# A change to a kernel

A Trainium2 kernel in raw Bass. Each change is traced through the code before it is run; then its result is given, and at the end why.

## The inputs

From the reference program:

~~~python
D_MODEL = 1024
BATCH = 1
SEQ = 512
DEPTH = 1
MEM_LEN = 256
ROPE_THETA = 10000.0
EPS = 1e-6
Q_BLOCK = 128
DSA_HEADS = 8
DSA_HEAD_DIM = 64
IDX_HEADS = 8
IDX_DIM = 64
TOPK_MAX = 256
MLA_HEADS = 8
MLA_NOPE = 64
MLA_ROPE = 32
MLA_QK = MLA_NOPE + MLA_ROPE
MLA_V = 64
MLA_Q_RANK = 256
MLA_KV_RANK = 128
MEM_HEADS = 4
MEM_HEAD_DIM = 64
N_GROUPS = 4
EXPERTS_PER_GROUP = 4
N_EXPERTS = N_GROUPS * EXPERTS_PER_GROUP
TOPK_IN_GROUP = 2
D_EXPERT = 256
DSA_WIDTH = DSA_HEADS * DSA_HEAD_DIM
MLA_WIDTH = MLA_HEADS * MLA_V
IN_SIZES = (DSA_WIDTH, DSA_HEAD_DIM, DSA_HEAD_DIM, IDX_HEADS * IDX_DIM, IDX_DIM, IDX_HEADS,
            MLA_Q_RANK, MLA_KV_RANK, MLA_ROPE, D_MODEL, D_MODEL)
IN_OFFSETS = tuple(int(v) for v in np.cumsum(IN_SIZES)[:-1])
N_IN = int(sum(IN_SIZES))
DEPTH_2 = 2
HEAD_DIM = 64
ROPE_DIM = HEAD_DIM // 4
ROPE_THETA_2 = 500000.0
FOX_HEADS = D_MODEL // (2 * HEAD_DIM)
NSA_HEADS = D_MODEL // (2 * HEAD_DIM)
NSA_KV_GROUPS = 2
CMP_BLOCK = 32
def setup_inputs(seed=0):
    out = dict(first_inputs(seed))
    for name, value in second_inputs(seed + 1).items():
        if name != "x":
            out[name + "_2"] = value
    return out
def setup_inputs(seed=0):
    import zlib
    import numpy as np
    out = dict(_drawn_inputs(seed))
    spreads = {}
    factors = {'dsa_q_norm_g': 8.0,
     'dsa_k_norm_g': 5.503,
     'mla_cq_norm_g': 7.129,
     'mla_ckv_norm_g': 7.236,
     'mla_q_norm_g': 8.0,
     'mla_k_norm_g': 7.876,
     'mem_x_norm_g': 5.473,
     'mem_q_norm_g': 7.843,
     'mem_k_norm_g': 8.0,
     'ev_cmp_pos_k_2': 200.0,
     'ev_cmp_pos_v_2': 78.064,
     'od_lambda_2': 8.0,
     'od_subln_g_2': 200.0,
     'moe_norm_g': 7.529,
     'moe_expert_bias': 8.0,
     'sandwich_g_2': 3.141,
     'mem_norm_g_2': 20.501}
    for name, (base, spread) in spreads.items():
        noise = np.random.default_rng([zlib.crc32(name.encode()), seed]).standard_normal(out[name].shape)
        drawn = base * np.exp(spread * noise) if base else spread * noise
        out[name] = __import__('jax').numpy.asarray(drawn.astype(out[name].dtype))
    for name, factor in factors.items():
        out[name] = (out[name] * factor).astype(out[name].dtype)
    return out
~~~

## The kernel

This version passes the check below. Parts that the changes do not touch are left out, as marked.

~~~python
import math
from collections import deque
from contextlib import ExitStack
import numpy as np
import concourse.bass as bass
import concourse.mybir as mybir
from concourse.alu_op_type import AluOpType as ALU
F32 = mybir.dt.float32
F32R = mybir.dt.float32r
I32 = mybir.dt.int32
ACT = mybir.ActivationFunctionType
AX = mybir.AxisListType.X
T = 512
NQ = 4
# ... lines 15 to 20 left out
NCMP = 31
# ... lines 22 to 25 left out
NBLK = 7
# ... lines 27 to 40 left out
def column(*parts):
    out = np.zeros((128, 1), np.float32)
    at = 0
    for p in parts:
        if isinstance(p, int):
            at += p
            continue
        out[at:at + len(p), 0] = p
        at += len(p)
    return out
SMALL = [
    ("g_attn", 8, lambda a: chunked(a["attn_norm_g"][0])),
    ("g_q", 1, lambda a: column(a["dsa_q_norm_g"][0], a["dsa_q_norm_g"][0])),
    ("g_k", 1, lambda a: column(a["dsa_k_norm_g"][0], a["dsa_k_norm_g"][0])),
    ("g_cq", 2, lambda a: chunked(a["mla_cq_norm_g"][0])),
    ("g_ckv", 1, lambda a: chunked(a["mla_ckv_norm_g"][0])),
# ... lines 57 to 63 stand in the diff
    ("g_memk", 1, lambda a: column(a["mem_k_norm_g"][0], a["mem_k_norm_g"][0])),
    ("g_moe", 8, lambda a: chunked(a["moe_norm_g"][0])),
    ("w_router", 160, lambda a: np.concatenate([a["moe_w_group"][0], a["moe_w_expert"][0]], axis=1)
        .reshape(8, 128, 20).transpose(1, 0, 2).reshape(128, 160)),
    ("e_bias", 16, lambda a: np.broadcast_to(a["moe_expert_bias"][0], (128, 16))),
# ... lines 69 to 90 left out
def shape_constants():
    ident = np.eye(128, dtype=np.float32)
# ... lines 93 to 97 left out
    tri = np.zeros((128, 512), np.float32)
# ... lines 99 to 106 left out
    inv = np.zeros((128, 3), np.float32)
    inv[:, 0] = np.tile(f64, 4)
    f32 = freqs(10000.0, 16)
    inv[:, 1] = np.tile(f32, 8)
    f16 = freqs(500000.0, 8)
    for h0 in (0, 64):
        inv[h0:h0 + 16, 2] = np.tile(f16, 2)
# ... lines 114 to 138 left out
class Plan:
# ... lines 140 to 142 left out
        self.at, self.slot, self.tile = {}, {}, {}
# ... lines 144 to 156 left out
        slots, before = rotation_of([HALVES_X if self.routed[m] else HALVES for m in halves])
        self.half = dict(zip(halves, slots))
        self.before = {m: None if b is None else halves[b] for m, b in zip(halves, before)}
# ... lines 160 to 165 left out
    def reachable(self, n, m):
        half, raw = self.before.get(n), self.raw_before[n]
# ... lines 168 to 171 left out
    users, slots, before = {}, [], []
# ... lines 173 to 178 left out
class Side:
# ... lines 180 to 185 left out
    def done(self, *key):
        if not key:
            self.steps += 1
            key = ("step", self.name, self.steps)
        name = f"{key[0]}_{self.name}"
        self.count[name] = self.count.get(name, 0) + 1
        self.plan.at[key] = (name, self.count[name])
        self.last = key
        return self.plan.sem(name), 1
    def landing(self, name, *key):
        self.count[name] = self.count.get(name, 0) + 16
        self.plan.at[key] = (name, self.count[name])
        self.last = key
        return self.plan.sem(name), 16
# ... lines 200 to 202 left out
    def wait_ge(self, *key):
        key = key or self.last
        if key not in self.plan.at:
            assert self.plan.dry, key
            return
        name, value = self.plan.at[key]
        if value > self.seen.get(name, 0):
            self.seen[name] = value
            self.e.wait_ge(self.plan.sem(name), value)
    def take(self, pool, *key):
        i, after = self.pools[pool].popleft()
        for k in after:
            self.wait_ge(*k)
        self.plan.slot[key] = i
        return i
    def give(self, pool, key, *after):
        self.pools[pool].append((self.plan.slot[key], after))
# ... lines 220 to 229 left out
def bc(ap, n):
# ... lines 231 to 233 left out
class Kernel:
    def __init__(self, nc, ctx, dram):
        self.nc, self.dram = nc, dram
        self.plan = Plan(nc, ctx)
        def sb(name, shape, dt=F32):
            return ctx.enter_context(nc.sbuf_tensor(name, shape, dt))
# ... lines 240 to 243 left out
        with ExitStack() as own:
            self.hl = own.enter_context(nc.sbuf_tensor("hl", [128, DC, T], F32R))
        self.S_l = sb("S_l", [128, DC, T])
        self.raw = sb("raw", [128, RAW, 1024])
        self.wh = sb("wh", [128, HALVES, 1024], F32R)
        self.wl = sb("wl", [128, HALVES, 1024], F32R)
        with ExitStack() as own:
            self.act = own.enter_context(nc.sbuf_tensor("act", [128, 32, T], F32R))
            self.Y = own.enter_context(nc.sbuf_tensor("Y", [128, DC, T], F32))
            self.wr = own.enter_context(nc.sbuf_tensor("wr", [128, 2, 160], F32R))
        with ExitStack() as own:
            def ob(name, shape, dt=F32):
                return own.enter_context(nc.sbuf_tensor(name, shape, dt))
# ... lines 257 to 266 left out
        self.area = sb("area", [128, 24, T])
        self.S = sb("Sb", [128, 2, NQ, T])
        self.PT = sb("PT", [128, NQ, T])
        self.PTf = self.PT[:, :, :].rearrange("p a b -> p (a b)")
        self.O = sb("O", [128, NQ, T])
        self.sel = sb("sel", [128, 3, T])
        self.tab = sb("tab", [128, 4, T])
        self.ta = sb("ta", [128, NTA, T])
        self.td = sb("td", [128, NTD, T])
# ... lines 276 to 280 left out
        self.stat = sb("stat", [128, NSA + NSD, 32])
        self.mis = sb("mis", [128, 512])
        self.banks = [ctx.enter_context(nc.psum_tensor(f"ps{i}", [128, T], F32))[:, :] for i in range(8)]
        self.ACC = self.banks[NBANK]
        self.ident, self.ones, self.blk = self.cs("ident"), self.cs("ones"), self.cs("blk")
        self.eps = self.cs("eps")
    def sm(self, name, j=0, n=1, rows=slice(0, 128)):
        a = SMALL_AT[name][0] + j
        return self.small[rows, a:a + n]
    def cs(self, name, j=0, n=None, rows=slice(0, 128)):
        a, w = CONST_AT[name]
        return self.const[rows, a + j:a + j + (w - j if n is None else n)]
# ... lines 293 to 299 left out
    def bank(self, *key):
        return self.banks[self.plan.slot.get(key, 0)]
    def tan(self, *key):
        return self.ta[:, self.plan.slot.get(key, 0), :]
    def tdn(self, *key):
        return self.td[:, self.plan.slot.get(key, 0), :]
    def st_a(self, *key):
        return self.stat[:, self.plan.slot.get(key, 0), :]
# ... lines 308 to 313 left out
    def tri(self, i):
        return self.cs("tri", 384 - 128 * i, 128 * (i + 1))
def weights_sp(K, me):
    plan, at, group = K.plan, 0, {}
# ... lines 318 to 338 left out
        me.e.dma_start(K.raw_tile(m), src).then_inc(*me.landing(f"raw{plan.at_raw[m]}", "raw", m))
        yield
def ahead(K, me, key=None):
    if key in K.plan.tile or key is None:
# ... lines 343 to 350 left out
        raw, (hi, lo) = K.raw_tile(m), K.halves(m)
# ... lines 352 to 377 left out
    end = b + 1
# ... lines 379 to 385 left out
def linear(K, me, key, name, layer, columns, src, m=128, n=T, row0=0, after=None):
    bank = K.banks[me.take("ps", *key)]
    for k, (hi, lo, ready) in enumerate(src):
        b = block(K, me, lo is not None, (name, layer, row0 + 128 * k, columns))
        tile, c = b // 8, slice(b % 8 * 128, b % 8 * 128 + m)
        last, end = k == len(src) - 1, padded(K, b) and not K.plan.dry
        for r in ready:
            me.wait_ge(*r)
        if lo is None:
            me.wait_ge("raw", tile)
            mm = me.e.matmul(bank[0:m, 0:n], raw_of(K, tile)[:, c], hi, start=k == 0, stop=last)
        else:
# ... lines 398 to 402 left out
            mm = me.e.matmul(bank[0:m, 0:n], wl[:, c], hi, start=False, stop=last)
# ... lines 404 to 415 left out
def linear_group(K, me, specs, src, norm=None):
    banks = [K.banks[me.take("ps", *key)] for key, *_ in specs]
    for k, (hi, lo, ready) in enumerate(src):
        first, last = k == 0, k == len(src) - 1
# ... lines 420 to 423 left out
        for bank, (key, name, layer, columns, m) in zip(banks, specs):
# ... lines 425 to 443 left out
def column_sums(K, me, acc, sq, key, first, last, rows=128, ncol=T, nh=1):
# ... lines 445 to 447 left out
        mm = me.e.matmul(acc[:, nh * i:nh * i + nh], sq[0:rows, 128 * i:128 * i + 128], rhs, start=first and i == 0,
                         stop=last and i == nt - 1)
    mm.then_inc(*me.done(*key))
def spread_root(K, me, key, s, inv, after, rows=128, ncol=T, nh=1):
    bank = K.banks[me.take("ps", *key)]
# ... lines 453 to 478 left out
        me.e.tensor_tensor(s, s, K.tan("sq", st, k), ALU.add).then_inc(*me.done("sqa", st, k))
# ... lines 480 to 492 left out
def root_act(K, me, st, acc, summed, width, ncol=T, nh=1):
# ... lines 494 to 498 left out
def root_dve(K, me, st, ncol=T, nh=1):
# ... lines 500 to 535 left out
    me.e.tensor_copy(K.R[:, :], K.bank("bc", st)).then_inc(*me.done("R", st))
# ... lines 537 to 543 left out
def rotate_pe(K, me, st, n, xn, rows, rmat):
    bank = K.banks[me.take("ps", "rot", st, n)]
    me.wait_ge("xh", st, n)
    me.e.matmul(bank[0:rows, :], K.cs(rmat, 0, rows, slice(0, rows)), xn, start=True, stop=True).then_inc(
        *me.done("rot", st, n))
    me.give("ps", ("rot", st, n), ("u", st, n))
def rotate_dve(K, me, st, n, dst, rows, tb, war):
    me.wait_ge("rot", st, n)
    me.wait_ge("tab", tb)
    for k in war:
        me.wait_ge(*k)
    me.e.tensor_tensor(dst, K.bank("rot", st, n)[0:rows, :], K.tab[0:rows, tb % 4 + 1, :], ALU.mult).then_inc(
        *me.done("u", st, n))
def rotate_pool(K, me, st, n, dst, xn, rows, tb):
    me.wait_ge("rot", st, n)
    me.wait_ge("tab", tb)
    me.e.tensor_tensor(xn, xn, K.tab[0:rows, tb % 4, :], ALU.mult).then_inc(*me.done("cosine", st, n))
    me.wait_ge("u", st, n)
    me.wait_ge("cosine", st, n)
    me.e.tensor_tensor(dst, dst, xn, ALU.add).then_inc(*me.done("tok", st, n))
def item(cols_, dst, rows=128, norm=None, rope=None, m=128, **kw):
    return dict(cols=cols_, dst=dst, rows=rows, norm=norm, rope=rope, m=m, **kw)
def heads_pe(K, me, st, weight, src, items, norm, group, done=False, values=None):
# ... lines 567 to 610 left out
def heads_act(K, me, st, items, norm, group, done=False):
# ... lines 612 to 634 left out
def scaled_var_dve(K, me, st, acc, norm, width, nh=1):
# ... lines 636 to 646 left out
def scaled_root_act(K, me, st, nh=1, late=None):
# ... lines 648 to 656 left out
def heads_dve(K, me, st, items, norm, group, done=False, values=None):
# ... lines 658 to 691 left out
                me.e.tensor_tensor(dst, src[0:rows, :], K.R[0:rows, :], ALU.mult).then_inc(*me.done("xh", st, n))
# ... lines 693 to 712 left out
    bank = K.banks[me.take("ps", "turn", st, n)]
# ... lines 714 to 718 left out
def values_pe(K, me, st, items, ntile=NQ, ticks=0):
# ... lines 720 to 723 left out
            linear(K, me, ("L", st, step), it["weight"], it.get("layer", 0), it["cols"], it["src"], it["m"], 128 * ntile,
                   after=[("vc", st, step)])
# ... lines 726 to 733 left out
    me.e.activation(K.ta[0:m, i, 0:128 * ntile], K.bank("L", st, n)[0:m, 0:128 * ntile], ACT.Copy).then_inc(
        *me.done("vc", st, n))
    me.give("ta", ("vc", st, n), ("turn", st, n))
def values_act(K, me, st, items, ntile=NQ, ticks=0):
# ... lines 738 to 745 left out
def values_out_dve(K, me, st, items, n, ntile, norm=None):
    m = items[n]["m"]
    dst, src = items[n]["dst"], by_tile(K.bank("turn", st, n)[:, 0:m * ntile], ntile)
# ... lines 749 to 753 left out
        me.e.tensor_tensor(dst, src, bc(K.rt[:, :], m), ALU.mult).then_inc(*me.done("val", st, n))
    else:
        me.e.tensor_copy(dst, src).then_inc(*me.done("val", st, n))
def values_dve(K, me, st, items, ntile=NQ, ticks=0, norm=None):
# ... lines 758 to 765 left out
def values_pool(K, me, st, items, ticks=0):
# ... lines 767 to 779 left out
        at = 256 * h if it["causal"] and g == 1 else 0
# ... lines 781 to 808 left out
    at = 0
# ... lines 810 to 822 left out
        at = 1024 * h + 512 * pk
    elif h == 0:
        at = (0, 512, 896)[pk]
    elif pk == 0:
        at = 1280
# ... lines 828 to 830 left out
def products_pe(K, me, a, p, pair):
# ... lines 832 to 836 left out
    for i, h in score_order(it):
# ... lines 838 to 841 left out
        for m, (l, r) in enumerate(mats):
            mm = me.e.matmul(K.bank("S", a, p, h, g)[:, c], l, r, start=m == 0, stop=m == len(mats) - 1)
# ... lines 844 to 860 left out
def values_products_pe(K, me, a, p, pair):
    it = pair[0]
    bank = K.ACC
# ... lines 864 to 868 left out
    for j in range(it["nkey"]):
        i0 = j if it["causal"] else 0
        pk, c0 = pack_of(it, j)
        for h in range(2):
            me.wait_ge("PT", a, p, h, pk)
            mm = me.e.matmul(bank[64 * h:64 * h + 64, 128 * i0:T], pair[h]["v"](j),
                             turned_at(K, a, it, p, h, pk)[:, c0:c0 + T - 128 * i0], start=j == 0, stop=j == it["nkey"] - 1)
    mm.then_inc(*me.done("pv", a, p))
def sums_spread_pe(K, me, a, p):
    bank = K.banks[me.take("ps", "rb", a, p)]
    r = K.st_d("sd", a, p)[:, 24:32]
    me.wait_ge("rsum", a, p)
    for i in range(NQ):
        for h in range(2):
            mm = me.e.matmul(bank[64 * h:64 * h + 64, 128 * i:128 * i + 128],
# ... lines 884 to 886 left out
def turned_copy(K, me, a, p, it, h, free):
    for pk, w in enumerate(pack_sizes(it)):
        if me.name == ("dve" if pk % 2 else "act"):
# ... lines 890 to 892 left out
            dst, src = turned_at(K, a, it, p, h, pk), K.bank("T", a, p, h, pk)[:, 0:w]
# ... lines 894 to 922 left out
        me.e.scalar_tensor_tensor(batch_of(s[:, 8:16], it, b), batch_of(s[:, 0:8], it, b), -1.0, batch_of(it["late"], it, b),
                                  ALU.mult, ALU.mult).then_inc(*me.done("nm", a, p, b))
        return
    me.e.tensor_scalar(batch_of(s[:, 8:16], it, b), batch_of(s[:, 0:8], it, b), -it["scale"], 1e28, ALU.mult,
                       ALU.min).then_inc(*me.done("nm", a, p, b))
def exp_act(K, me, a, p, it, b, first):
    s = K.st_d("sd", a, p)
    for h in range(2):
        for i in batches(it)[b]:
            w = it["width"](i)
            g, c = score_at(it, i, h)
            dst, n = probs(K, a, p, h, i)[:, 0:w], 4 * h + i
# ... lines 935 to 937 left out
            me.e.activation(dst, dst if it["mask"] else K.bank("S", a, p, h, g)[:, c], ACT.Exp, bias=s[:, 8 + n:9 + n],
                            scale=it["late"][:, n:n + 1] if "late" in it else it["scale"],
# ... lines 940 to 963 left out
def attention_pe(K, me, a, items, ticks=0):
# ... lines 965 to 979 left out
def attention_act(K, me, a, items, first=(), pt_first=(), ticks=0):
    pairs = pairs_of(items)
    for step in range(len(pairs) + 2):
        p = step - 1
        if step > 1:
            scales_act(K, me, a, p - 1, pairs[p - 1][0])
        me.tick(ticks)
        if 0 <= p < len(pairs):
            for h in range(2):
                turned_copy(K, me, a, p, pairs[p][0], h, pt_free(a, p, pt_first))
        for b in range(2):
            if step < len(pairs):
                exp_act(K, me, a, step, pairs[step][0], b, first)
        me.tick(ticks)
    me.alias("end", "act", a)
def attention_dve(K, me, a, items, first=(), pt_first=(), ticks=0):
    pairs = pairs_of(items)
    for step in range(len(pairs) + 2):
        p = step - 1
        if step < len(pairs):
            me.take("sd", "sd", a, step)
        if 0 <= p < len(pairs) and not K.second[a]:
            for h in range(2):
                turned_copy(K, me, a, p, pairs[p][0], h, pt_free(a, p, pt_first))
        if step < len(pairs):
            max_dve(K, me, a, step, pairs[step][0], 0, first)
        if step > 1:
            out_dve(K, me, a, p - 1, pairs[p - 1][0])
        if step < len(pairs):
            max_dve(K, me, a, step, pairs[step][0], 1, first)
        me.tick(ticks)
        if 0 <= p < len(pairs):
            if K.second[a]:
                for h in range(2):
                    turned_copy(K, me, a, p, pairs[p][0], h, pt_free(a, p, pt_first))
            sums_dve(K, me, a, p, pairs[p])
        me.tick(ticks)
    me.alias("end", "dve", a)
def scales_act(K, me, a, p, it):
# ... lines 1019 to 1022 left out
    me.e.activation(whole_at(K, it), K.bank("rb", a, p), ACT.Copy).then_inc(*me.done("rbs", a, p))
# ... lines 1024 to 1036 left out
    K.o_last[c] = key
def causal(q, k, scale, v, tok, v_tok, c, mask=None, add=False, extra=None, **kw):
    def mats(i):
        out = [(q[:, 128 * i:128 * i + 128], k[:, 0:128 * (i + 1)])]
        return out + (extra(i) if extra else [])
    return dict(mats=mats, width=lambda i: 128 * (i + 1), mask=mask, scale=scale, nkey=NQ, causal=True, v=v, tok=tok,
                v_tok=v_tok, c=c, add=add, **kw)
def whole_out(K, me, st, at, ready, war):
    for c in range(4):
        if me.name == ("pool" if c % 2 else "dve"):
# ... lines 1047 to 1049 left out
            me.e.tensor_copy(K.area[:, at + c, :], K.O[:, c, :]).then_inc(*me.done("whole", st, c))
def halves_of(K, me, st, c, hi, lo, src, ready, war, eng):
    if me.name == "act":
# ... lines 1053 to 1055 left out
        me.e.activation(hi, src, ACT.Copy).then_inc(*me.done("hi", st, c))
# ... lines 1057 to 1066 left out
def angle_table(K, me, tb, j, pos, scratch, free, war=()):
# ... lines 1068 to 1071 left out
    if me.name == "dve":
# ... lines 1073 to 1077 left out
        me.e.tensor_scalar(ang, posf, K.cs("inv", j, 1), None, ALU.mult).then_inc(*me.done("ang", tb))
# ... lines 1079 to 1081 left out
    for odd in range(2):
        r = turns[odd % len(turns)]
        if me.name == "dve":
# ... lines 1085 to 1091 left out
            if odd and len(turns) == 1:
                me.wait_ge("sine", tb, 0)
# ... lines 1094 to 1100 left out
        if me.name == "act":
# ... lines 1102 to 1104 left out
            me.e.activation(K.tab[:, tb % 4 + odd, :], r, ACT.Sin).then_inc(*me.done("sine", tb, odd))
# ... lines 1106 to 1108 left out
def select_dve(K, me):
    for step in range(16):
        for i in range(1, NQ):
            acc, top = K.sel[:, i - 1, 0:128 * (i + 1)], K.mis[:, 64 + 8 * i:72 + 8 * i]
            me.wait_ge("score", i)
# ... lines 1114 to 1120 left out
        acc = K.sel[:, i - 1, 0:128 * (i + 1)]
        me.wait_ge("picked", 15, i)
        me.e.tensor_scalar(acc, acc, -2e38, NEG, ALU.is_ge, ALU.mult).then_inc(*me.done("mask", i))
        yield
def idle_steps(n):
# ... lines 1126 to 1131 stand in the diff
def head_sums(K, me, acc, sq, key, column, ones, first=False, last=False, rows=slice(0, 128)):
    for i in range(NQ):
        mm = me.e.matmul(column(acc, i), sq[rows, 128 * i:128 * i + 128], ones, start=first and i == 0,
                         stop=last and i == NQ - 1)
    mm.then_inc(*me.done(*key))
def key_spread_pe(K, me, n):
# ... lines 1138 to 1154 stand in the diff
    pairs, fours = K.blk[:, 0:128:64], K.cs("blk4")
    for c in range(4):
        me.wait_ge("sq", "kn", c)
        head_sums(K, me, acc, K.tan("sq", "kn", c), ("ss", "kn", c), lambda acc, i: slot_columns(acc, i, c), pairs, last=c == 3)
    me.alias("ss", "mlak")
    me.give("ps", ("acc", "mlak"), ("var", "mlak"))
    for c in range(2):
        linear(K, me, ("L", "qn", c), "mla_w_uq", 0, K.c_qn[c], K.src_q, 128, after=[("qn", c)])
    acc_q = K.banks[me.take("ps", "acc", "mlaq")]
    for r in range(2):
        rotate_pe(K, me, "mlar", 1 + r, K.tdn("xh", "mlar", 1 + r), 128, "r32")
# ... lines 1166 to 1172 stand in the diff
            linear(K, me, ("L", "qn", c), "mla_w_uq", 0, K.c_qn[c], K.src_q, 128, after=[("qn", c)])
    for c in range(4):
        me.wait_ge("sq", "qn", c)
        head_sums(K, me, acc_q, K.tan("sq", "qn", c), ("ss", "qn", c), lambda acc, i: slot_columns(acc, i, c), pairs, last=c == 3)
    me.alias("ss", "mlaq")
    me.give("ps", ("acc", "mlaq"), ("var", "mlaq"))
def square_of(K, me, key, src, summed, rows=slice(0, 128)):
    i = me.take("ta", "sq", *key)
    me.e.activation(K.ta[rows, i, :], src, ACT.Square).then_inc(*me.done("sq", *key))
    me.give("ta", ("sq", *key), summed)
def heads_root_act(K, me, st, scale=1.0):
    i = me.take("sa", "stat", st)
    me.wait_ge("var", st)
# ... lines 1186 to 1239 stand in the diff
        gained(1 + r, K.bank("L", "qr", r), K.sm("g_mqr"))
    scaled_var_dve(K, me, "mlak", K.bank("acc", "mlak"), None, 96, 8)
    me.tick()
    s = K.st_a("stat", "mlak")
# ... lines 1244 to 1256 stand in the diff
    me.wait_ge("root", "mlaq")
    for r in range(2):
        late = K.late_mla[:, 16 * r:16 * r + 16].rearrange("p (b a i) -> p i a b", b=2, a=2)
        root = K.st_a("stat", "mlaq").rearrange("p (i r a b) -> p r i a b", i=NQ, r=2, a=2)[:, r]
# ... lines 1261 to 1272 stand in the diff
               item(cols(A_IK, A_IK + 64) * 2, a[:, 4, :], rope=("r64", 0))]
    K.i_idx += [item(cols(A_IQ + 128 * c, A_IQ + 128 * c + 128), a[:, c, :], rope=("r64", 0)) for c in range(4)]
    late = K.mis[:, 160:192]
    K.i_qa = [item(cols(A_Q + 128 * c, A_Q + 128 * c + 128), a[:, 20 + c, :], norm=(2, 64, K.sm("g_q")), rope=("r64", 0),
                   late=(late[:, 8 * c:8 * c + 8], 64 ** -0.5)) for c in range(4)]
    late_qa = late
    src_q = [(O[:, c, :], None, [("lat", c)]) for c in range(2)]
    src_kv = [(O[:, 2, :], None, [("lat", 2)])]
# ... lines 1281 to 1306 stand in the diff
    K.i_dv = [dict(weight="w_in", cols=cols(A_V, A_V + 64), src=K.h("n0"), m=64, dst=dv, war=war)]
    def dsa_mask(i):
        return K.tri(0) if i == 0 else K.sel[:, i - 1, 0:128 * (i + 1)]
    K.i_dsa = []
    for n in range(8):
        rows = slice(64 * (n % 2), 64 * (n % 2) + 64)
        K.i_dsa.append(causal(a[rows, 20 + n // 2, :], a[rows, 4, :], 64 ** -0.5, lambda j: dv[:, j, :],
                              [("tok", "qa", n // 2), ("tok", "ka", 0)], [("val", "dv", 0)], n // 2, dsa_mask,
                              late=late_qa[:, 8 * (n // 2):8 * (n // 2) + 8], late_tok=[("late", ("qa", n // 2))],
# ... lines 1316 to 1322 left out
def mixer_pe(K, me):
# ... lines 1324 to 1326 left out
    bank = K.banks[me.take("ps", "iw")]
    me.wait_ge("tok", "idx", 0)
# ... lines 1329 to 1332 left out
    for i in range(1, NQ):
        w = 128 * (i + 1)
        for n in range(8):
            rows = slice(64 * (n % 2), 64 * (n % 2) + 64)
            bank = K.banks[me.take("ps", "rel", i, n)]
            me.wait_ge("tok", "idx", 1)
            me.wait_ge("tok", "idx", 2 + n // 2)
# ... lines 1340 to 1345 left out
    for first, n, _, _ in lat_steps():
        acc = K.banks[me.take("ps", "acc", "lat", first)]
# ... lines 1348 to 1372 left out
def mixer_act(K, me):
    me.e.dma_start(K.const[:, 0:129], K.dram["d_const"][:, 0:129]).then_inc(*me.landing("const0", "const0"))
# ... lines 1375 to 1394 left out
    for first, n, width, _ in lat_steps():
# ... lines 1396 to 1402 left out
        me.wait_ge("bc", ("lat", first))
        me.e.activation(K.ta[:, i, :], K.bank("bc", ("lat", first)), ACT.Copy).then_inc(*me.done("rk", "lat", first))
        me.give("ta", ("rk", "lat", first), ("lat", first + n - 1))
    for _ in angle_table(K, me, 2, 1, None, angle_scratch(K), ()):
        pass
# ... lines 1408 to 1414 stand in the diff
    parts_of(K, me, "oa", 4, 0, lambda c: K.O[:, c, :], [("out", "dsa", c) for c in range(4)], [("end", "pe", "dsa")])
    parts_of(K, me, "ob", 4, 8, lambda c: K.area[:, 16 + c, :], [("whole", "ob", c) for c in range(4)],
             [("end", "pe", "dsa")])
    me.beside = angle_table(K, me, 4, 2, None, later_scratch(K), (), [("end", "pe", "dsa")])
    for step in range(2 * DC + 1):
# ... lines 1420 to 1425 left out
        if m >= 0:
# ... lines 1427 to 1429 left out
            me.e.activation(K.ta[:, i, :], K.tdn("scaled_gate", m), ACT.Sigmoid).then_inc(*me.done("sig", m))
# ... lines 1431 to 1436 left out
def mixer_dve(K, me):
# ... lines 1438 to 1451 left out
    for i in range(1, NQ):
        w = 128 * (i + 1)
        acc = K.sel[:, i - 1, 0:w]
# ... lines 1455 to 1464 left out
        me.e.tensor_tensor(acc, acc, K.tri(i), ALU.add).then_inc(*me.done("score", i))
    me.beside = select_dve(K, me)
# ... lines 1467 to 1470 left out
    for first, n, width, gain in lat_steps():
        scaled_var_dve(K, me, ("lat", first), K.bank("acc", "lat", first), "n0", width)
        root_dve(K, me, ("lat", first))
        for c in range(first, first + n):
            me.wait_ge("rk", "lat", first)
            me.wait_ge("ang", 2)
            me.e.scalar_tensor_tensor(K.O[:, c, :], K.bank("lat_", c), K.sm(gain, c - first), K.tan("rk", "lat", first),
                                      ALU.mult, ALU.mult).then_inc(*me.done("lat", c))
# ... lines 1479 to 1485 stand in the diff
    me.flush()
    attention_dve(K, me, "dsa", K.i_dsa, first=[("end", "pe", "mla_att")], pt_first=[("pv", "mla_att", 3)])
    parts_of(K, me, "oa", 4, 0, lambda c: K.O[:, c, :], [("out", "dsa", c) for c in range(4)], [("end", "pe", "dsa")])
    parts_of(K, me, "ob", 4, 8, lambda c: K.area[:, 16 + c, :], [("whole", "ob", c) for c in range(4)],
             [("end", "pe", "dsa")])
    free = [("end", "pe", "dsa")] + [(h, "oa", 1) for h in ("hi", "lo")]
    me.beside = angle_table(K, me, 4, 2, K.O[:, 0, :].bitcast(I32), later_scratch(K), free)
    for step in range(2 * DC + 1):
# ... lines 1494 to 1499 left out
        if m >= 0:
# ... lines 1501 to 1505 left out
            me.e.tensor_tensor(K.td[:, i, :], K.bank("gate", m), K.R[:, :], ALU.mult).then_inc(*me.done("scaled_gate", m))
# ... lines 1507 to 1516 left out
def mixer_pool(K, me):
    for k in range(DC):
        first_ahead(K, me, k)
# ... lines 1520 to 1526 stand in the diff
    for b in range(NBLK):
        me.e.dma_start(K.dram["d_xs"][128 * b:128 * b + 128, :], zeros).then_inc(*me.landing("zeros", "zeros", b))
    for c in range(3):
# ... lines 1530 to 1541 left out
    me.e.dma_start(K.O[:, 0, :].bitcast(I32), K.dram["d_pos"][:, 1, :]).then_inc(*me.landing("pos2", "pos", 4))
    for step in range(2 * DC + 1):
# ... lines 1544 to 1547 left out
        if m >= 0 and m % 2:
# ... lines 1549 to 1551 left out
            me.e.tensor_tensor(u, u, K.tan("sig", m), ALU.add).then_inc(*me.done("merged", m // 2))
# ... lines 1553 to 1560 left out
def residual_pe(K, me, v, name, layer, src, norm=None, side=None):
# ... lines 1562 to 1574 left out
def residual_act(K, me, v, norm, side=None):
# ... lines 1576 to 1589 left out
def residual_dve(K, me, v, before, norm, side=None):
# ... lines 1591 to 1609 left out
def residual_pool(K, me, v, norm, side=None):
# ... lines 1611 to 1621 left out
def sandwich_pe(K, me, v, name, layer, src, side=None):
# ... lines 1623 to 1632 left out
def sandwich_act(K, me, v, norm, side=None):
# ... lines 1634 to 1643 left out
def sandwich_dve(K, me, v, gain_j, before, norm, war=(), side=None):
    for step in range(DC + 1):
# ... lines 1646 to 1649 left out
        if step:
# ... lines 1651 to 1654 left out
            me.e.tensor_copy(K.Y[:, n, :], K.bank("sw", v, n)).then_inc(*me.done("y", v, n))
    add_normed_dve(K, me, v, gain_j, before, norm, side)
def sandwich_pool(K, me, v, before, norm, side=None):
# ... lines 1658 to 1696 left out
def add_normed_dve(K, me, v, gain_j, before, norm, side):
# ... lines 1698 to 1700 left out
    for n in range(DC + 1):
        memory_ahead(K, me, side, n)
        if n < DC:
            y = K.Y[:, n, :]
            me.wait_ge("bc", ("y", v))
            me.wait_ge(*K.y_last(v, n))
            me.e.scalar_tensor_tensor(y, y, K.sm("sand", gain_j + n), K.bank("bc", ("y", v)), ALU.mult, ALU.mult).then_inc(
# ... lines 1708 to 1715 left out
def add_x(K, me, v, n, before):
    if me.name == ("pool" if n % 2 else "dve"):
        me.wait_ge("ys", v, n)
        me.wait_ge(*before, n)
        me.e.tensor_tensor(K.xT[:, n, :], K.xT[:, n, :], K.Y[:, n, :], ALU.add).then_inc(*me.done("x", v, n))
# ... lines 1721 to 1848 left out
def memory_tables(K, s, norm):
    m, at = K.mem[s], K.mem[s]["at"]
    late = [K.mis[:, 192 + 8 * c:200 + 8 * c] for c in range(2)]
# ... lines 1852 to 2102 left out
    def bank(i):
        return K.bank("moe", i)
# ... lines 2105 to 2546 left out
def compressed_side(K, me):
    e, a = me.e, K.area
    for s, at, tok, pos_ in ((0, 4, ("tok", "nsa", 4), "pos_k"), (1, 5, ("tok", "nsa", 5), "pos_v")):
        for half in range(2):
            if me.name == "dve":
                X = block_half(K, s, half)
# ... lines 2553 to 3212 left out
def turned(x):
    return np.ascontiguousarray(x[0].T.reshape(DC, 128, -1).transpose(1, 0, 2))
# ... lines 3215 to 3246 left out
~~~

## The check

Each version is built for the chip and then run in the instruction-level simulator with its race detector on. The run must end, and the outputs must be finite and agree with the reference within bounds. A version can fail by a data race, a semaphore race, a deadlock, NaN or inf, wrong values, a read of memory that it has not written, or a refusal by the build. The simulator fills memory that was never written with NaN and refuses most reads of bytes that still belong to an earlier tile. The race detector takes semaphore waits and drains, with what follows from them, as order. Queue order serves between TensorE's matmuls and transposes, except in the row-tile case below; on another engine it does not order a compute instruction's write after an earlier compute instruction's read, whatever the distance. It also counts as data races, when nothing orders them, two engines on one PSUM bank and 32-partition quadrant, reads included; two matmuls from different row tiles of one tiling mode into one bank and quadrant; and two Pool instructions in which different Q7 cores both read or both write the same 16 partitions, the cores being counted from each operand's start partition. A wait on an engine's compute instruction covers its earlier compute instructions. Most reads of SBUF or PSUM bytes last written under another tensor's name are refused, padding included.

## Change 1, to the kernel above

~~~diff
--- before.py
+++ after.py
@@ -57,7 +57,7 @@
     ("g_mqn", 1, lambda a: column(*[a["mla_q_norm_g"][0][0:64]] * 2)),
     ("g_mqr", 1, lambda a: column(*[a["mla_q_norm_g"][0][64:96]] * 4)),
     ("g_mkn", 1, lambda a: column(*[a["mla_k_norm_g"][0][0:64]] * 2)),
-    ("g_mkr", 1, lambda a: column(*[a["mla_k_norm_g"][0][64:96]] * 4)),
+    ("g_mk", 1, lambda a: column(a["mla_k_norm_g"][0])),
     ("g_memx", 8, lambda a: chunked(a["mem_x_norm_g"][0])),
     ("g_mem", 8, lambda a: chunked(a["mem_norm_g"][0])),
     ("g_memq", 1, lambda a: column(a["mem_q_norm_g"][0], a["mem_q_norm_g"][0])),
@@ -1126,6 +1126,10 @@
     for _ in range(n):
         yield
 ORDER = (0, 2, 1, 3)
+COMMON = slice(64, 96)
+def four_rows(h):
+    at = 32 * ORDER.index(h)
+    return slice(at, at + 32)
 def slot_columns(acc, i, c):
     at = 8 * i + 4 * (c // 2) + c % 2
     return acc[:, at:at + 3:2]
@@ -1138,17 +1142,21 @@
     bank = K.banks[me.take("ps", "bc", "mlak", n)]
     me.wait_ge("wide", n)
     for i in range(NQ):
-        mm = me.e.matmul(bank[:, 128 * i:128 * i + 128], K.wide(n)[:, 128 * i:128 * i + 128], K.ident, start=True, stop=True)
+        mm = me.e.matmul(bank[0:96, 128 * i:128 * i + 128], K.wide(n)[:, 96 * i:96 * i + 96], K.ident, start=True, stop=True)
     mm.then_inc(*me.done("bc", "mlak", n))
     me.give("ps", ("bc", "mlak", n), ("keys", n))
 def latent_pe(K, me):
-    rotate_pe(K, me, "mlar", 0, K.tdn("xh", "mlar", 0), 128, "r32")
+    bank = K.banks[me.take("ps", "rot", "mlar", 0)]
+    me.wait_ge("xh", "mlar", 0)
+    me.e.matmul(bank[0:96, :], K.cs("r32", 0, 96, COMMON), K.tdn("xh", "mlar", 0)[COMMON, :], start=True, stop=True).then_inc(
+        *me.done("rot", "mlar", 0))
+    me.give("ps", ("rot", "mlar", 0), ("u", "mlar", 0))
     for c in range(4):
         linear(K, me, ("L", "kn", c), "mla_w_ukv", 0, K.c_kn[c], K.src_kv, 128, after=[("raw", "kn", c)])
     acc = K.banks[me.take("ps", "acc", "mlak")]
     me.wait_ge("sq", "kpe")
-    head_sums(K, me, acc, K.tan("sq", "kpe"), ("ss", "kpe"), lambda acc, i: acc[:, 8 * i:8 * i + 8], K.ones[64:96, 0:8], first=True,
-              rows=slice(64, 96))
+    head_sums(K, me, acc, K.tan("sq", "kpe"), ("ss", "kpe"), lambda acc, i: acc[:, 8 * i:8 * i + 8], K.ones[COMMON, 0:8], first=True,
+              rows=COMMON)
     for r in range(2):
         linear(K, me, ("L", "qr", r), "mla_w_uq", 0, K.c_qr[r], K.src_q, 128)
         me.give("ps", ("L", "qr", r), ("xh", "mlar", 1 + r))
@@ -1166,7 +1174,7 @@
         me.wait_ge("sq", "qr", r)
         head_sums(K, me, acc_q, K.tan("sq", "qr", r), ("ss", "qr", r), lambda acc, i: acc[:, 8 * i + 4 * r:8 * i + 4 * r + 4], fours,
                   first=r == 0)
-    for n in range(6):
+    for n in range(8):
         key_spread_pe(K, me, n)
         if n % 2 and n < 5:
             c = 2 + n // 2
@@ -1186,54 +1194,57 @@
     me.e.activation(K.stat[:, i, :], K.st_d("var", st), ACT.Sqrt, scale=scale).then_inc(*me.done("root", st))
 def latent_act(K, me):
     me.wait_ge("tok", "idx", 0)
-    square_of(K, me, ("kpe",), K.area[64:96, 19, :], ("ss", "kpe"), slice(64, 96))
+    square_of(K, me, ("kpe",), K.common, ("ss", "kpe"), COMMON)
     for c in range(4):
         me.wait_ge("L", "kn", c)
         square_of(K, me, ("kn", c), K.bank("L", "kn", c), ("ss", "kn", c))
-        me.e.activation(K.kn[c], K.bank("L", "kn", c), ACT.Copy).then_inc(*me.done("raw", "kn", c))
+        for g in range(2):
+            rows = slice(64 * g, 64 * g + 64)
+            me.e.activation(K.k_head[2 * c + g][0:64, :], K.bank("L", "kn", c)[rows, :], ACT.Copy,
+                            scale=K.sm("g_mkn", rows=rows)).then_inc(*me.done("raw", "kn", c))
     for r in range(2):
         me.wait_ge("L", "qr", r)
         square_of(K, me, ("qr", r), K.bank("L", "qr", r), ("ss", "qr", r))
     heads_root_act(K, me, "mlak")
-    me.give("sa", ("stat", "mlak"), ("wide", 5))
+    me.give("sa", ("stat", "mlak"), ("wide", 7))
     me.wait_ge("end", "pe", "score")
     for c in range(4):
         me.wait_ge("L", "qn", c)
         square_of(K, me, ("qn", c), K.bank("L", "qn", c), ("ss", "qn", c))
-        me.e.activation(K.qn[c], K.bank("L", "qn", c), ACT.Copy, scale=K.sm("g_mqn")).then_inc(*me.done("qn", c))
+        for g in range(2):
+            rows = slice(64 * g, 64 * g + 64)
+            me.e.activation(K.q_head[2 * c + g][0:64, :], K.bank("L", "qn", c)[rows, :], ACT.Copy,
+                            scale=K.sm("g_mqn", rows=rows)).then_inc(*me.done("qn", c))
     heads_root_act(K, me, "mlaq", 96.0)
     me.give("sa", ("stat", "mlaq"), ("late", "mlaq"))
 def widened_dve(K, me, n):
-    inv = K.st_a("stat", "mlak").rearrange("p (i s) -> p i s", i=NQ)
-    if n < 4:
-        at, rows = 4 * (n // 2) + n % 2, 64
-        heads = inv[:, :, at:at + 3:2]
-    else:
-        at, rows = 4 * (n - 4), 32
-        heads = inv[:, :, at:at + 4]
-    g = 128 // rows
+    at = n // 4 * 4 + ORDER.index(n % 4)
+    inv = K.st_a("stat", "mlak").rearrange("p (i s) -> p i s", i=NQ)[:, :, at]
     if n >= 2:
         me.wait_ge("bc", "mlak", n - 2)
-    me.e.tensor_copy(K.wide(n).rearrange("p (i g m) -> p i g m", i=NQ, g=g),
-                     heads.unsqueeze(3).broadcast_to([128, NQ, g, rows])).then_inc(*me.done("wide", n))
+    me.e.tensor_copy(K.wide(n)[:, 0:96 * NQ].rearrange("p (i m) -> p i m", i=NQ),
+                     inv.unsqueeze(2).broadcast_to([128, NQ, 96])).then_inc(*me.done("wide", n))
 def keys_dve(K, me, n):
     me.wait_ge("bc", "mlak", n)
-    bank = K.bank("bc", "mlak", n)
-    if n < 4:
-        me.wait_ge("raw", "kn", n)
-        me.e.scalar_tensor_tensor(K.kn[n], K.kn[n], K.sm("g_mkn"), bank, ALU.mult, ALU.mult).then_inc(*me.done("keys", n))
-    else:
-        me.wait_ge("tok", "mlar", 0)
-        me.e.tensor_tensor(K.kr[n - 4], K.turned_key, bank, ALU.mult).then_inc(*me.done("keys", n))
+    me.wait_ge("raw", "kn", n // 2)
+    me.wait_ge("kr", n)
+    key = K.k_head[n][0:96, :]
+    me.e.tensor_tensor(key, key, K.bank("bc", "mlak", n)[0:96, :], ALU.mult).then_inc(*me.done("keys", n))
 def latent_dve(K, me):
     def gained(n, src, gain):
         i = me.take("td", "xh", "mlar", n)
         me.e.tensor_scalar(K.td[:, i, :], src, gain, None, ALU.mult).then_inc(*me.done("xh", "mlar", n))
         me.give("td", ("xh", "mlar", n), ("tok", "mlar", n))
-    me.wait_ge("rep", 3)
-    gained(0, K.four_keys, K.sm("g_mkr"))
+    me.wait_ge("tok", "idx", 0)
+    i = me.take("td", "xh", "mlar", 0)
+    me.e.tensor_scalar(K.td[COMMON, i, :], K.common, K.sm("g_mk", rows=COMMON), None, ALU.mult).then_inc(*me.done("xh", "mlar", 0))
+    me.give("td", ("xh", "mlar", 0), ("kr", 7))
     me.tick(3)
-    rotate_dve(K, me, "mlar", 0, K.turned_key, 128, 2, ())
+    me.wait_ge("rot", "mlar", 0)
+    me.wait_ge("tab", 2)
+    me.wait_ge("sq", "kpe")
+    me.e.tensor_tensor(K.common, K.bank("rot", "mlar", 0)[COMMON, :], K.tab[COMMON, 3, :], ALU.mult).then_inc(
+        *me.done("u", "mlar", 0))
     me.tick()
     for r in range(2):
         me.wait_ge("sq", "qr", r)
@@ -1244,13 +1255,13 @@
     me.wait_ge("root", "mlak")
     me.e.reciprocal(s, s).then_inc(*me.done("inv", "mlak"))
     me.wait_ge()
-    for n in range(7):
-        if n < 6:
+    for n in range(9):
+        if n < 8:
             widened_dve(K, me, n)
         if n:
             keys_dve(K, me, n - 1)
         if n < 2:
-            rotate_dve(K, me, "mlar", 1 + n, K.qr[n], 128, 2, [("end", "pe", "score")])
+            rotate_dve(K, me, "mlar", 1 + n, K.qr[n], 128, 2, ())
         me.tick()
     scaled_var_dve(K, me, "mlaq", K.bank("acc", "mlaq"), None, 96, 8)
     me.tick()
@@ -1261,12 +1272,29 @@
         for i in range(NQ):
             me.e.reciprocal(late[:, i], root[:, i]).then_inc(*me.done("late", "mlaq"))
 def latent_pool(K, me):
-    for n, dst in enumerate((K.turned_key, *K.qr)):
-        rotate_pool(K, me, "mlar", n, dst, K.tdn("xh", "mlar", n), 128, 2)
-def four_keys_pool(K, me):
-    me.wait_ge("tok", "idx", 0)
-    for g in range(4):
-        me.e.dma_start(K.four_keys[32 * g:32 * g + 32, :], K.area[64:96, 19, :]).then_inc(*me.landing("rep", "rep", g))
+    xn = K.tdn("xh", "mlar", 0)[COMMON, :]
+    me.wait_ge()
+    me.wait_ge("rot", "mlar", 0)
+    me.wait_ge("tab", 2)
+    me.e.tensor_tensor(xn, xn, K.tab[COMMON, 2, :], ALU.mult).then_inc(*me.done("cosine", "mlar", 0))
+    me.wait_ge("u", "mlar", 0)
+    me.wait_ge("cosine", "mlar", 0)
+    for n in range(8):
+        me.e.tensor_tensor(K.k_head[n][COMMON, :], K.common, xn, ALU.add).then_inc(*me.done("kr", n))
+    for r in range(2):
+        xn = K.tdn("xh", "mlar", 1 + r)
+        me.wait_ge()
+        me.wait_ge("rot", "mlar", 1 + r)
+        me.e.tensor_tensor(xn, xn, K.tab[:, 2, :], ALU.mult).then_inc(*me.done("cosine", "mlar", 1 + r))
+        me.wait_ge("u", "mlar", 1 + r)
+        me.wait_ge("cosine", "mlar", 1 + r)
+        me.wait_ge("end", "pe", "score")
+        for h in range(4):
+            rows = four_rows(h)
+            me.wait_ge()
+            me.e.tensor_tensor(K.q_head[4 * r + h][COMMON, :], K.qr[r][rows, :], xn[rows, :], ALU.add).then_inc(
+                *me.done("tok", "mlar", 1 + r))
+    me.wait_ge()
 def mixer_tables(K):
     a, O = K.area, K.O
     K.i_idx = [item(cols(A_IW, A_IW + 8) + (None,) * 56 + cols(A_KPE, A_KPE + 32), a[0:96, 19, :], 96, m=96),
@@ -1281,26 +1309,19 @@
     war = [("end", "pe", "score")]
     late = K.mis[:, 128:160]
     K.late_mla, K.src_q, K.src_kv = late, src_q, src_kv
-    K.qn, K.qr, K.kn, K.kr = ([a[:, n, :] for n in at] for at in (range(4), range(4, 6), range(6, 10), range(10, 12)))
-    K.turned_key, K.four_keys = a[:, 12, :], a[:, 13, :]
-    K.wide = lambda n: a[:, 14 + n % 2, :]
+    K.q_head, K.k_head = ([a[:, n + h, :] for h in range(8)] for n in (0, 8))
+    K.common = a[COMMON, 19, :]
+    K.qr, K.wide = [K.S[:, 0, 2 + r, :] for r in range(2)], lambda n: K.S[:, 0, n % 2, :]
     K.c_kn = [cols(256 * c, 256 * c + 64) + cols(256 * c + 128, 256 * c + 192) for c in range(4)]
     K.c_qn = [cols(192 * c, 192 * c + 64) + cols(192 * c + 96, 192 * c + 160) for c in range(4)]
     K.c_qr = [sum((cols(96 * (4 * r + h) + 64, 96 * (4 * r + h) + 96) for h in ORDER), ()) for r in range(2)]
     vb = a[:, 16:20, :]
     K.i_vb = [dict(weight="mla_w_ukv", cols=cols(256 * c + 64, 256 * c + 128) + cols(256 * c + 192, 256 * c + 256),
-                   src=src_kv, m=128, dst=vb[:, :, 128 * c:128 * c + 128], war=[("sq", "kpe"), ("rep", 3)]) for c in range(4)]
-    K.i_mla_att = []
-    for n in range(8):
-        c, r = n // 2, n // 4
-        rows = slice(64 * (n % 2), 64 * (n % 2) + 64)
-        four = slice(32 * ORDER.index(n % 4), 32 * ORDER.index(n % 4) + 32)
-        def turned(i, r=r, four=four):
-            return [(K.qr[r][four, 128 * i:128 * i + 128], K.kr[r][four, 0:128 * (i + 1)])]
-        K.i_mla_att.append(causal(K.qn[c][rows, :], K.kn[c][rows, :], 96 ** -0.5, lambda j, n=n: vb[:, j, 64 * n:64 * n + 64],
-                                  [("qn", c), ("keys", c), ("tok", "mlar", 1 + r), ("keys", 4 + r)], [("val", "vb", c)], c, K.tri,
-                                  extra=turned, war=[("end", "pe", "vb")], late=late[:, 8 * c:8 * c + 8],
-                                  late_tok=[("late", "mlaq")]))
+                   src=src_kv, m=128, dst=vb[:, :, 128 * c:128 * c + 128], war=[("kr", 7)]) for c in range(4)]
+    K.i_mla_att = [causal(K.q_head[n][0:96, :], K.k_head[n][0:96, :], 96 ** -0.5, lambda j, n=n: vb[:, j, 64 * n:64 * n + 64],
+                          [("qn", n // 2), ("tok", "mlar", 1 + n // 4), ("keys", n)], [("val", "vb", n // 2)], n // 2, K.tri,
+                          war=[("end", "pe", "vb")], late=late[:, 8 * (n // 2):8 * (n // 2) + 8],
+                          late_tok=[("late", "mlaq")]) for n in range(8)]
     war = [("end", "pe", "mla_att")]
     K.i_ka = [item(cols(A_K, A_K + 64) * 2, a[:, 4, :], norm=(2, 64, K.sm("g_k")), rope=("r64", 0), war=war)]
     dv = a[:, 5, 0:256].rearrange("p (i m) -> p i m", i=NQ)
@@ -1408,7 +1429,7 @@
     heads_act(K, me, "qa", K.i_qa, "n0", 0)
     latent_act(K, me)
     values_act(K, me, "vb", K.i_vb)
-    attention_act(K, me, "mla_att", K.i_mla_att, first=[("sine", 2, 1), ("zeros", NBLK - 1)], pt_first=[("sine", 2, 1)])
+    attention_act(K, me, "mla_att", K.i_mla_att, first=[("keys", 7), ("tok", "mlar", 2), ("zeros", NBLK - 1)], pt_first=[("sine", 2, 1)])
     heads_act(K, me, "ka", K.i_ka, "n0", 0)
     values_act(K, me, "dv", K.i_dv)
     attention_act(K, me, "dsa", K.i_dsa, first=[("end", "pe", "mla_att")], pt_first=[("pv", "mla_att", 3)])
@@ -1479,7 +1500,7 @@
     heads_dve(K, me, "qa", K.i_qa, "n0", 0)
     latent_dve(K, me)
     values_dve(K, me, "vb", K.i_vb)
-    attention_dve(K, me, "mla_att", K.i_mla_att, first=[("sine", 2, 1), ("zeros", NBLK - 1)], pt_first=[("sine", 2, 1)], ticks=2)
+    attention_dve(K, me, "mla_att", K.i_mla_att, first=[("keys", 7), ("tok", "mlar", 2), ("zeros", NBLK - 1)], pt_first=[("sine", 2, 1)], ticks=2)
     whole_out(K, me, "ob", 16, [("out", "mla_att", c) for c in range(4)], [("end", "pe", "mla_att")])
     heads_dve(K, me, "ka", K.i_ka, "n0", 0)
     values_dve(K, me, "dv", K.i_dv, norm="n0")
@@ -1520,7 +1541,6 @@
         squares_pool(K, me, "n0", k)
     me.wait_ge("const")
     heads_pool(K, me, "idx", K.i_idx)
-    four_keys_pool(K, me)
     zeros = K.S[:, 1, :, :].rearrange("p a b -> p (a b)")[:, 0:ROW]
     me.e.memset(zeros, 0.0).then_inc(*me.done("zero"))
     me.wait_ge()
~~~

### Trace

1. Hunks in order.
 - `SMALL`: `g_mkr` becomes `g_mk`, 96 gains in rows 0..95, width still 1.
 - `COMMON`, `four_rows` added.
 - `key_spread_pe`: output `bank[0:96]`, `wide` read in strides of 96.
 - `latent_pe`: head-common rotation on partitions 64..95; 8 spreads instead of 6.
 - `latent_act`: per-head copies into `k_head` and `q_head` with gain; `sa` release moves to `("wide", 7)`.
 - `widened_dve`, `keys_dve`, `latent_dve`: one head each; `K.common` overwritten in place; 9 loop trips; qr loses its score wait.
 - `latent_pool`: new, with semaphore `kr_pool`; `four_keys_pool` and `rep` removed.
 - `mixer_tables`: heads in `area` 0..7 and 8..15, `wide` and `qr` in `K.S[:, 0]`; `vb` war becomes `("kr", 7)`.
 - Attention `first` lists changed; the Pool call removed.

2. Gains and layout. `column` puts rotary gains at rows 64..95, where `K.sm("g_mk", rows=COMMON)` reads. `g_mkn` and `g_mqn` repeat 64 values, so rows 64..127 serve the odd head. Each copy reads PSUM rows 64g with scale rows 64g and writes rows 0..63; input and scale share their start partition, and starts 0 and 64 are quadrant starts.

3. Is the statistic slot right? `slot_columns` puts c=0 in slots 0,2 (heads 0,1) and c=1 in 1,3 (heads 2,3). `widened_dve` uses `ORDER.index`: heads 0,1,2,3 give 0,2,1,3. Head 5: 4+2=6; c=2 has slots 4,6. They agree. `c_qr` places head `ORDER[b]` in block b; `four_rows(1)` is 64..95, block 2, `ORDER[2]`=1.

4. Spread shapes: 4×96 = 384 columns written in a 512 wide row, read as `96*i:96*i+96`, last 288..384. With the identity this gives `[96, 128]` per tile. No unwritten column is read. Wide 0 and 1 need no spread; wide 2 waits bc 0, and wide 7 waits bc 5.

5. The first rotation has K=32 at partition 64 on both operands and M=96. The r32 rows 64..95 should feed output columns 64..95; its builder is left out, but full-width use on four 32-row blocks implies the block-diagonal form. Only the COMMON rows of the td slot are written, and only they are read. The result is taken from bank rows 64..95.

6. Can `K.common` be overwritten while still read? Its earlier readers are the ACT square and the DVE gain. DVE waits `("sq", "kpe")`. Waiting `("rot", "mlar", 0)` follows PE's own wait for xh, which orders DVE's earlier read. Both are ordered.

7. Pool, first part: `me.wait_ge()` on the last Pool key, then cosine on 64..95, then waits for u and cosine, then eight adds all starting at 64. The Q7 mapping is the same for all eight and their outputs are disjoint. The td slot returns on `("kr", 7)`, after the last read.

8. Pool, second part: `me.wait_ge()` awaits kr 7 before the 128-partition cosine changes the core mapping. Each of the four adds is preceded by `me.wait_ge()`; for h=1 it reads rows 64..95 and writes 64..95, for h=3 it reads 96..127. Both inputs share a start partition, and successive adds are separated by the waits. The trailing wait protects the next helper. The lines between the zero DMAs and this helper are left out, so the instruction behind the first `me.wait_ge()` is not visible.

9. Repeated keys: `done("raw", "kn", c)` and `done("qn", c)` run twice. `at[key]` keeps the larger count, so a PE or DVE wait covers both halves. `tok` is incremented four times in the same way, as `late` already was. `kr` takes the place of the `rep` semaphore.

10. Is `K.S[:, 0]` free when wide and qr are written? The old `first` list shows earlier users ended at sine 2,1 and zeros. Zeros live in `S[:, 1]`. DVE waits `("tab", 2)` before u of mlar 0, ahead of every wide or qr write; where `tab` is recorded is left out, but it already gated reads of the whole table. At attention, `("keys", 7)` follows bc 7, hence all PE reads of wide, and `("tok", "mlar", 2)` follows the last Pool read of qr. Dropping the sine entry is covered through DVE's tab wait.

11. Area 0..7: ACT and Pool both wait `("end", "pe", "score")` before q_head writes. Area 8..15 is written by ACT in rows 0..63 and by Pool in 64..95, disjoint; DVE multiplies after `raw` and `kr`. Area 16..19 is untouched until vb, whose `("kr", 7)` implies u and thus `sq kpe`. The `rep` DMAs no longer read row 19, so no lost wait remains.

12. Deadlock? DVE trip 0: wide 0, then rot 1, which PE issues before any spread. Trip 1: keys 0 needs bc 0, raw 0, kr 0; kr depends only on early u and cosine. Middle trip 4: wide 4 needs bc 2, keys 3 needs bc 3. Trip 8: keys 7. If seven pool banks rotate with acc_q held, bc 6 reuses the bank of L qn 2, which needs ACT's third qn square; three ta slots suffice. NTA is left out, but four kn squares and two qr squares already pass through that pool. `("wide", 7)` precedes the mlaq root in every chain.

13. Pair tokens: both items of a pair formerly had equal `tok` lists; now `("keys", n)` differs. Would PE miss keys of the odd head if the left-out line reads only `pair[0]`? Before attention, `values_pe` takes banks for four L vb and four turn vb tiles. Eight takes run past the seven pool banks at most, so the bank released on `("keys", 7)` has been taken and waited for. Either reading is ordered.

14. Score algebra: 64 plain and 32 rotary rows are contracted together at K=96, the same sum as two accumulated matmuls; keys are gain times inverse root, with squares taken before the gain. `extra` falls to its default.

15. Weighing: no fault follows from the printed lines. The riskiest access is the reuse of `K.S[:, 0]` for wide and qr, closed by `me.wait_ge("tab", 2)` before it and `("keys", 7), ("tok", "mlar", 2)` after it. What remains is bank or ta pressure and the unseen Pool neighbour. The forecast is a pass.

Verdict before the run: it passes the check (chance of passing: 79 in 100).

### Result

The version passed the check. It also gave the right result on a Trainium2 chip.

## Why change 1 passed

A near version failed with a data race:

~~~text
RaceCondition: Single-core race (core 0)
WRITE(O) without proper synchronization with prior op WRITE(Y) that updates s_rep to 16, but this WRITE only waited on s_rep >= 0. The prior op is SDMA packets on SWDGE queue 0 (qPoolDynamic) engines 0,1,2,3,4,5,6,7,8,9,10,11,12,13,14,15 (#0 on engine 0).
Prior Instruction I-20459 :  PL DMACopy wait:S[s_xh_dve]>=1 out=[dt.float32@Y_set+2560:[[4096, 32], [1, 512]]] in=[dt.float32@area_set+796160:[[12288, 32], [1, 512]]] queue=qPoolDynamic mode=Copy oob_is_err=True cce_op=AluOpType.bypass single_packet=False ant_dge_precooked=False  update:S[s_rep]+=16
[cut]
~~~

From that version to this one (the hunks that bear on the fault; 11 others are left out):

~~~diff
--- before.py
+++ after.py
@@ -1243,8 +1236,14 @@
         me.e.tensor_scalar(K.td[:, i, :], src, gain, None, ALU.mult).then_inc(*me.done("xh", "mlar", n))
         me.give("td", ("xh", "mlar", n), ("tok", "mlar", n))
-    me.wait_ge("rep", 3)
-    gained(0, K.four_keys, K.sm("g_mkr"))
+    me.wait_ge("tok", "idx", 0)
+    i = me.take("td", "xh", "mlar", 0)
+    me.e.tensor_scalar(K.td[COMMON, i, :], K.common, K.sm("g_mk", rows=COMMON), None, ALU.mult).then_inc(*me.done("xh", "mlar", 0))
+    me.give("td", ("xh", "mlar", 0), ("kr", 7))
     me.tick(3)
-    rotate_dve(K, me, "mlar", 0, K.turned_key, 128, 2, ())
+    me.wait_ge("rot", "mlar", 0)
+    me.wait_ge("tab", 2)
+    me.wait_ge("sq", "kpe")
+    me.e.tensor_tensor(K.common, K.bank("rot", "mlar", 0)[COMMON, :], K.tab[COMMON, 3, :], ALU.mult).then_inc(
+        *me.done("u", "mlar", 0))
     me.tick()
     for r in range(2):
@@ -1284,10 +1292,8 @@
         for h in range(4):
             rows = four_rows(h)
-            me.e.tensor_tensor(K.q_head[4 * r + h][64:96, :], K.qr[r][rows, :], xn[rows, :], ALU.add).then_inc(
+            me.wait_ge()
+            me.e.tensor_tensor(K.q_head[4 * r + h][COMMON, :], K.qr[r][rows, :], xn[rows, :], ALU.add).then_inc(
                 *me.done("tok", "mlar", 1 + r))
-def four_keys_pool(K, me):
-    me.wait_ge("tok", "idx", 0)
-    for g in range(4):
-        me.e.dma_start(K.four_keys[32 * g:32 * g + 32, :], K.area[64:96, 19, :]).then_inc(*me.landing("rep", "rep", g))
+    me.wait_ge()
 def mixer_tables(K):
     a, O = K.area, K.O
@@ -1305,7 +1311,6 @@
     K.late_mla, K.src_q, K.src_kv = late, src_q, src_kv
     K.q_head, K.k_head = ([a[:, n + h, :] for h in range(8)] for n in (0, 8))
-    K.qr, K.kn = [a[:, 16 + r, :] for r in range(2)], [K.Y[:, c, :] for c in range(4)]
-    K.turned_key, K.four_keys = K.Y[:, 4, :], K.Y[:, 5, :]
-    K.wide = lambda n: K.Y[:, 6 + n % 2, :]
+    K.common = a[COMMON, 19, :]
+    K.qr, K.wide = [K.S[:, 0, 2 + r, :] for r in range(2)], lambda n: K.S[:, 0, n % 2, :]
     K.c_kn = [cols(256 * c, 256 * c + 64) + cols(256 * c + 128, 256 * c + 192) for c in range(4)]
     K.c_qn = [cols(192 * c, 192 * c + 64) + cols(192 * c + 96, 192 * c + 160) for c in range(4)]
@@ -1537,5 +1542,4 @@
     me.wait_ge("const")
     heads_pool(K, me, "idx", K.i_idx)
-    four_keys_pool(K, me)
     zeros = K.S[:, 1, :, :].rearrange("p a b -> p (a b)")[:, 0:ROW]
     me.e.memset(zeros, 0.0).then_inc(*me.done("zero"))
~~~

The place most likely to break is the home of the new scratch rows. The near version set `K.turned_key, K.four_keys = K.Y[:, 4, :], K.Y[:, 5, :]`. `Y` is allocated in an `ExitStack` that closes before `O` is allocated.

The message's destination, `Y_set+2560` with a row of 4096, is `Y[0:32, 5, :]`, the g=0 copy in `four_keys_pool`. Its source is `area` row 19 from partition 64. The DMA was reported against a write of `O`, so those bytes are shared.

The `O` write is likely `K.O[:, c, :]` in the `("lat", c)` loop. DVE issues that loop before `latent_dve`, where the near version first waited `("rep", 3)`. "only waited on s_rep >= 0" fits this. The message does not name the second instruction.

The rule comes from the message: a write to bytes that a DMA writes must be ordered after that DMA's completion, here by a wait on the DMA's semaphore. The DMA page of the Trainium skill likewise makes the full completion increment the proof that data has landed.

This version has no such DMA. The rotation runs once on `K.common = a[COMMON, 19, :]`, and `K.qr` and `K.wide` lie in `K.S[:, 0]`. `("tab", 2)` precedes their first writes, and `first=[("keys", 7), ("tok", "mlar", 2), ...]` follows their last reads.

The trace in hindsight. The forecast was right. Steps 6, 10 and 11 decided it: the in-place write of `K.common`, the `K.S` scratch, and the absence of the `rep` DMAs.

Step 11 is false in "Area 16..19 is untouched until vb": DVE rewrites rows 64..95 of `area` 19 at u, and Pool reads them for eight adds. The `("kr", 7)` wait still covers both. Step 1 also calls `latent_pool` new, but the function was there before and the change rewrites its body.

The trace never asked which tensors share bytes with the scratch, which was the near version's fault.

Steps 5, 8, 10, 12 and 13 leaned on left-out lines. Step 12's "three ta slots suffice" and "If seven pool banks rotate" were guesses. The pass settles the checker's view of the Pool neighbour, the bank pressure and the r32 rows.

To carry over. When scratch moves into a tensor allocated in a closed `ExitStack`, check which later tensors share its bytes, and that their writers wait for the scratch's DMAs. When the staging DMA is removed instead, check the last read of any operand now overwritten in place.
